# Hybrid trunk block: HGRN heads, differential attention, gated branches, output projection

A Trainium2 kernel in Tile, and a series of changes to it. Each change is traced through the code, then its result is given.

The kernel streams weight pieces of 2048 columns through `wraw`, splits each chunk into `hi` and `lo` tiles on ACT and DVE, and sums three matmuls per product in PSUM. Sixteen mixer units, eight gate units, eight branch units and four `out_unit` passes run through one `plan`. A piece of kind "P" uses eight plain block products, while kind "S" uses seven products in the Strassen-Winograd manner, with left-hand sums held in `sf` tiles from `sp` or `sp2` and banks `P1`, `p5`, `P6`, `P7` beside banks 0 to 3. Head and attention work is queued by `later` and issued by `step`, whose PE parts run only after pieces in `OPEN`, in `spare` banks. Semaphores are generated from the tile accesses, and a tile's slot is reused once the last access to the earlier tile is done.

## The inputs

The reference program's inputs, by name, type and shape:

~~~text
x: float32 [1, 256, 4096]
norm_w: float32 [1, 4096]
w_in: float32 [1, 4096, 24576]
lower_bound_table: float32 [2, 2048]
hgrn_norm_w: float32 [1, 128]
lambda_q1: float32 [1, 128]
lambda_k1: float32 [1, 128]
lambda_q2: float32 [1, 128]
lambda_k2: float32 [1, 128]
subln_w: float32 [1, 256]
w_branch_a: float32 [1, 2048, 4096]
w_branch_b: float32 [1, 2048, 4096]
w_out: float32 [1, 4096, 4096]
final_w: float32 [4096]
~~~

## The kernel

This version passes the check below.

~~~python
from collections import deque
from contextlib import ExitStack
import concourse.bass as bass
import concourse.tile as tile
from concourse import mybir
from concourse.masks import make_identity
from concourse._compat import with_exitstack
F32 = mybir.dt.float32
F32R = mybir.dt.float32r
AF = mybir.ActivationFunctionType
ALU = mybir.AluOpType
AX = mybir.AxisListType
PSUM = bass.MemoryType.PSUM
DRAM = bass.MemoryType.DRAM
P = 128
D = 4096
S = 256
KT = D // P
CHUNK = 64
NCH = S // CHUNK
HPG = 4
A_GROUPS = 4
A_HEADS = 16
B_HEADS = 8
BHPG = 2
NORM_EPS = 1e-6
SUBLN_EPS = 1e-5
NEG = -1e30
LAM_INIT = 0.2
SCALE = 128 ** -0.5
PIECE = 2048
LOAD_AHEAD = 3
HALF = PIECE // 2
SPLIT_AHEAD = 5
HEAD = 4
AHEAD = 100
@with_exitstack
def trunk_kernel(ctx, tc, xT, x, nw, w_mix, w_gate, w_branch, w_out, lbt, hnw, lamv, slw, fw, out):
    nc = tc.nc
    act, dve, pool, pe = nc.scalar, nc.vector, nc.gpsimd, nc.tensor
    const = ctx.enter_context(tc.tile_pool(name="const", bufs=1))
    uy = ctx.enter_context(tc.tile_pool(name="uy", bufs=8))
    wraw = ctx.enter_context(tc.tile_pool(name="wraw", bufs=3))
    whi = ctx.enter_context(tc.tile_pool(name="whi", bufs=6))
    wlo = ctx.enter_context(tc.tile_pool(name="wlo", bufs=6))
    sp = ctx.enter_context(tc.tile_pool(name="sp", bufs=6))
    gp = ctx.enter_context(tc.tile_pool(name="gp", bufs=5))
    psb = ctx.enter_context(tc.tile_pool(name="psb", bufs=1, space=PSUM))
    dram = ctx.enter_context(tc.tile_pool(name="dram", bufs=1, space=DRAM))
    def bank(b, names=(0, 1, 2, 3, "P1", "p5", "P6", "P7")):
        return psb.tile([P, 512], F32, name="ps_w", tag=f"b{names.index(b)}")
    def spare(shape, name):
        spare.at += 1
        return psb.tile(shape, F32, name=name, tag=f"b{(6, 7, 4, 5)[spare.at % 4]}")
    spare.at = -1
    def f32(ap):
        return ap.bitcast(F32)
    warm = const.tile([P, 1], F32, name="warm")
    dve.memset(warm, 0.0)
    act.activation(warm, warm, AF.Copy)
    idle = const.tile([P, 512], mybir.dt.bfloat16, name="idle")
    dve.memset(idle, 0.0)
    ps_idle = spare([P, 512], "ps_idle")
    for _ in range(10):
        pe.matmul(ps_idle, idle[:, :P], idle, start=True, stop=True)
    nw_sb = const.tile([P, KT], F32, name="nw_sb")
    pool.dma_start(nw_sb, nw)
    ident = const.tile([P, P], F32, name="ident")
    make_identity(nc, ident)
    ones = const.tile([P, P], F32, name="ones")
    pool.memset(ones, 1.0)
    eps_a = const.tile([P, 1], F32, name="eps_a")
    pool.memset(eps_a, NORM_EPS)
    eps_b = const.tile([P, 1], F32, name="eps_b")
    pool.memset(eps_b, SUBLN_EPS)
    class Stream:
        def __init__(self):
            self.src = []
            self.kind = []
            self.chunks = []
            self.first = []
            self.raw = {}
            self.split = {}
            self.loaded = 0
            self.done = 0
            self.ring = [(whi, wlo)]
            self.at = 0
            self.ahead = SPLIT_AHEAD
        def append(self, src, kind):
            i = len(self.src)
            self.src.append(src)
            self.kind.append(kind)
            self.first.append(len(self.chunks))
            self.chunks.extend((i, c) for c in range(4 if kind == "S" else 2))
        def load_to(self, n):
            while self.loaded < min(n, len(self.src)):
                i = self.loaded
                t = wraw.tile([P, PIECE], F32, name="w", tag="w")
                self.raw[i] = t
                self.loaded += 1
                if i > 1:
                    m = HALF if i < HEAD else PIECE
                    for c in range(0, PIECE, m):
                        self.load_part(i, c, m)
        def load_part(self, i, c, n):
            nc.sync.dma_start(self.raw[i][:, c : c + n], self.src[i][:, c : c + n])
        def tiles(self):
            a, b = self.ring[self.at % len(self.ring)]
            self.at += 1
            hi = a.tile([P, HALF], F32R, name="hi", tag="hi")
            lo = b.tile([P, HALF], F32R, name="lo", tag="lo")
            return hi, lo
        def sums(self, i):
            w = self.raw[i]
            t2 = w[:, 1536:2048]
            dve.tensor_tensor(t2, w[:, 0:512], t2, op=ALU.subtract)
            b = w[:, 512:1536].rearrange("p (a c) -> p a c", a=2)
            dve.tensor_tensor(b, b, t2.unsqueeze(1).to_broadcast([P, 2, 512]), op=ALU.subtract)
        def split_to(self, n):
            while self.done < min(n, len(self.chunks)):
                i, c = self.chunks[self.done]
                self.load_to(i + 1)
                hi, lo = self.tiles()
                with tc.high_priority(AHEAD):
                    o = c * HALF
                    if self.kind[i] == "S":
                        if c == 0:
                            w = self.raw[i]
                            dve.tensor_tensor(w[:, 0:512], w[:, 0:512], w[:, 512:1024], op=ALU.add)
                        if c == 2:
                            self.sums(i)
                        o = (1024, 0, 1536, 512)[c]
                    t = self.raw[i][:, o:]
                    w = 512 if c == 2 else HALF
                    m = HALF // 2 if i < HEAD // 2 else w
                    for k in range(0, w, m):
                        act.activation(hi[:, k : k + m], t[:, k : k + m], AF.Copy)
                        dve.tensor_tensor(lo[:, k : k + m], t[:, k : k + m], f32(hi[:, k : k + m]), op=ALU.subtract)
                if c == (3 if self.kind[i] == "S" else 1):
                    del self.raw[i]
                self.split[self.done] = (hi, lo)
                self.done += 1
        def take(self, i):
            for n in range(self.first[i], self.first[i] + (4 if self.kind[i] == "S" else 2)):
                self.split_to(n + self.ahead)
                yield self.split.pop(n)
    stream = Stream()
    u = [uy.tile([P, 4, 2, S], F32R, name="u", tag="uy") for _ in range(8)]
    def load_x(c, t, k=0, n=4, q=nc.sync):
        q.dma_start(t[:, k : k + n], xT[:, 4 * c + k : 4 * c + k + n, :])
    def split_u(c, t, ut, ks=range(4)):
        for k in ks:
            kt = 4 * c + k
            act.activation(ut[:, k, 0, :], t[:, k, :], AF.Copy, scale=nw_sb[:, kt : kt + 1])
            dve.scalar_tensor_tensor(
                ut[:, k, 1, :], t[:, k, :], nw_sb[:, kt : kt + 1], f32(ut[:, k, 0, :]),
                op0=ALU.mult, op1=ALU.subtract,
            )
    rstd = const.tile([P, 2], F32, name="rstd")
    rstd_bc = const.tile([P, S], F32, name="rstd_bc")
    ssq_x = const.tile([P, 2, 4], F32, name="ssq_x")
    def x_square(i, t):
        r, c = i // 4, i % 4
        nc.sync.dma_start(t, x[r * P : (r + 1) * P, c * 1024 : (c + 1) * 1024])
        act.activation(t, t, AF.Square, accum_out=ssq_x[:, r, c : c + 1])
    def x_rstd():
        ms = const.tile([P, 2], F32, name="ms")
        dve.tensor_reduce(ms, ssq_x, axis=AX.X, op=ALU.add)
        act.activation(ms, ms, AF.Sqrt, scale=1.0 / D, bias=eps_a)
        dve.reciprocal(rstd, ms)
        for t in range(2):
            dve.tensor_scalar(rstd_bc[:, t * P : (t + 1) * P], ident, rstd[:, t : t + 1], None, op0=ALU.mult)
    def x_rstd_bc():
        ps = spare([P, 512], "ps_r")
        pe.matmul(ps[:, :S], ones, rstd_bc, start=True, stop=True)
        act.activation(rstd_bc, ps[:, :S], AF.Copy)
    todo = deque()
    def later(f, pe_=False):
        todo.append((f, pe_))
    def step(n):
        for _ in range(2):
            if not todo or (todo[0][1] and n not in OPEN):
                return
            f, pe_ = todo.popleft()
            if f is not None:
                f()
            if not pe_:
                return
    OPEN = (14, 15, 0, 1, 2)
    plan = []
    def add(srcs, fn, kinds, post=None):
        for n, s in enumerate(srcs):
            stream.append(s, kinds[n])
            plan.append((n, fn, post))
    def run(upto):
        for i in range(run.at, upto):
            n, fn, post = plan[i]
            stream.load_to(i + LOAD_AHEAD)
            for c, (hi, lo) in enumerate(stream.take(i)):
                fn(n, c, hi, lo)
            if post:
                post(n)
            step(n)
        run.at = upto
    run.at = 0
    ORDER = ((0, 1), ("p5", "P1"), ("P6",), ("P7", 2))
    def block(t, n):
        return 2 * t + n
    def wide_unit(srcs, kinds, pf, sf, bank, final, post=None, tail=1, kt0=0, pre=None):
        last = len(srcs) - 1
        left = {}
        for kind in kinds:
            for b in (("P1", "p5", "P6", "P7", 0, 1, 2) if kind == "S" else (0, 0, 1, 1, 2, 2, 3, 3)):
                left[b] = left.get(b, 0) + 3
        mixed = "S" in kinds
        ps, sb, held, todo_b = {}, {}, {}, []
        def mm(b, uh, ul, wh, wl):
            if b not in ps:
                ps[b] = bank(b)
                first = True
            else:
                first = False
            for a, w in ((uh, wh), (uh, wl), (ul, wh)):
                left[b] -= 1
                pe.matmul(ps[b], a, w, start=first, stop=left[b] == 0)
                first = False
            if left[b] == 0:
                todo_b.append(b)
                with tc.high_priority(AHEAD):
                    flush()
        def flush():
            while True:
                for b in todo_b:
                    if b in (0, 1, 2, 3) and mixed and ("c", b) not in sb:
                        continue
                    break
                else:
                    return
                todo_b.remove(b)
                evict(b)
        def evict(b):
            if b in (0, 1, 2, 3):
                final(b // 2, b % 2, ps[b], sb.get(("c", b)))
                return
            t = sb[b] = gp.tile([P, 512], F32, name="ut", tag="gt")
            if b == "P1":
                act.activation(t, ps[b], AF.Copy)
                sb["c", 0] = t
            elif b == "p5":
                act.activation(t, ps[b], AF.Copy)
            elif b == "P6":
                dve.tensor_tensor(t, ps[b], sb["P1"], op=ALU.add)
            else:
                dve.tensor_tensor(t, ps[b], sb["P6"], op=ALU.add)
                sb["c", 2] = t
                dve.tensor_tensor(sb["P6"], sb["p5"], sb["P6"], op=ALU.subtract)
                sb["c", 1] = sb["P6"]
                dve.tensor_tensor(sb["p5"], sb["p5"], t, op=ALU.subtract)
                sb["c", 3] = sb["p5"]
        def plain(n, c, hi, lo, blocks):
            kt = kt0 + 2 * n + c
            for t, m in blocks:
                o = 512 * (m if c else 1 - m)
                uh, ul = (pf[kt // 4][:, kt % 4, a, t * P : (t + 1) * P] for a in range(2))
                mm(block(t, m), uh, ul, hi[:, o : o + 512], lo[:, o : o + 512])
        def fn(n, c, hi, lo):
            if pre and c == 0:
                pre(n)
            if kinds[n] == "S":
                for i, b in enumerate(ORDER[c]):
                    t = {"P1": (0, 0), 0: (0, 1), 2: (1, 1)}.get(b)
                    if t:
                        kt = kt0 + 2 * n + t[1]
                        uh, ul = (pf[kt // 4][:, kt % 4, a, t[0] * P : (t[0] + 1) * P] for a in range(2))
                    else:
                        s = {"p5": 0, "P6": 1, "P7": 2, 1: 3}[b]
                        uh, ul = (sf[kt0 // 2 + n][:, s, a, :] for a in range(2))
                    mm(b, uh, ul, hi[:, i * 512 : (i + 1) * 512], lo[:, i * 512 : (i + 1) * 512])
                return
            if n <= last - tail:
                plain(n, c, hi, lo, [(t, m if c else 1 - m) for t in range(2) for m in range(2)])
                return
            held[n, c] = hi, lo
            if n < last or c == 0:
                return
            for blocks in ([[(t, 1 - m)] for t in range(2) for m in range(2)] if tail == 1
                           else [[(0, 0), (0, 1)], [(1, 0)], [(1, 1)]]):
                for (k, c2), w in held.items():
                    plain(k, c2, *w, blocks)
        add(srcs, fn, kinds, post)
    PLAIN = ["P"] * 16
    def mix(n, s):
        return ["S" if i in s else "P" for i in range(n)]
    def gate_unit(q, kinds, sf, bank, post=None):
        def final(t, n, ps, g):
            if g is None:
                g = gp.tile([P, 512], F32, name="gt", tag="gt")
                act.activation(g, ps, AF.Sigmoid)
            else:
                dve.tensor_tensor(g, ps, g, op=ALU.add)
                act.activation(g, g, AF.Sigmoid)
            pool.dma_start(g_dram[2 * q + n][t], g)
        wide_unit([w_gate[q, n] for n in range(16)], kinds, u, sf, bank, final, post)
    def s_form(f):
        s = gp.tile([P, 4, P], F32, name="s", tag="gt")
        a11, a21, a12, a22 = (f[:, k, t * P : (t + 1) * P] for k in range(2) for t in range(2))
        dve.tensor_tensor(s[:, 0], a21, a22, op=ALU.add)
        dve.tensor_tensor(s[:, 1], s[:, 0], a11, op=ALU.subtract)
        dve.tensor_tensor(s[:, 2], a21, a11, op=ALU.subtract)
        dve.tensor_tensor(s[:, 3], a12, s[:, 1], op=ALU.subtract)
        t = s_pool().tile([P, 4, 2, P], F32R, name="sf", tag="sf")
        act.activation(t[:, :, 0, :], s, AF.Copy)
        dve.tensor_tensor(t[:, :, 1, :], s, f32(t[:, :, 0, :]), op=ALU.subtract)
        return t
    def p_form(ut, k, f):
        act.activation(ut[:, k : k + 2, 0, :], f, AF.Copy)
        dve.tensor_tensor(ut[:, k : k + 2, 1, :], f, f32(ut[:, k : k + 2, 0, :]), op=ALU.subtract)
    def joined(n):
        f = gp.tile([P, 2, S], F32, name="f", tag="gt")
        t, k = u[n // 2], 2 * (n % 2)
        dve.tensor_tensor(f, f32(t[:, k : k + 2, 0, :]), f32(t[:, k : k + 2, 1, :]), op=ALU.add)
        return f
    lb = const.tile([P, A_HEADS], F32, name="lb")
    oml = const.tile([P, A_HEADS], F32, name="oml")
    hnw_sb = const.tile([P, 1], F32, name="hnw_sb")
    slw_sb = const.tile([P, 2], F32, name="slw_sb")
    nlam = const.tile([P, 1], F32, name="nlam")
    cmask = const.tile([P, S], F32, name="cmask")
    o_dram = [dram.tile([P, 4, S], F32, name=f"o_dram{g}") for g in range(8)]
    g_dram = [[dram.tile([P, 512], F32, name=f"g_dram{b}_{t}") for t in range(2)] for b in range(16)]
    def tables():
        t2 = const.tile([P, 2, A_HEADS], F32, name="t2")
        nc.sync.dma_start(t2, lbt)
        nc.sync.dma_start(hnw_sb, hnw)
        nc.sync.dma_start(slw_sb, slw)
        lv = const.tile([P, 4], F32, name="lv")
        nc.sync.dma_start(lv, lamv)
        mxt = const.tile([P, A_HEADS], F32, name="mxt")
        dve.tensor_tensor(mxt, t2[:, 0, :], t2[:, 1, :], op=ALU.max)
        for r in range(2):
            dve.tensor_tensor(t2[:, r, :], t2[:, r, :], mxt, op=ALU.subtract)
        act.activation(t2, t2, AF.Exp)
        dve.tensor_tensor(mxt, t2[:, 0, :], t2[:, 1, :], op=ALU.add)
        dve.reciprocal(mxt, mxt)
        dve.tensor_tensor(lb, t2[:, 0, :], mxt, op=ALU.mult)
        dve.tensor_scalar(oml, lb, -1.0, 1.0, op0=ALU.mult, op1=ALU.add)
        pr = const.tile([P, 2], F32, name="pr")
        dve.tensor_tensor(pr, lv[:, 0:2], lv[:, 2:4], op=ALU.mult)
        ps = spare([P, 512], "ps_l")
        pe.matmul(ps[:, 0:2], ones, pr, start=True, stop=True)
        act.activation(pr, ps[:, 0:2], AF.Exp)
        dve.tensor_tensor(nlam, pr[:, 1:2], pr[:, 0:1], op=ALU.subtract)
        dve.tensor_scalar(nlam, nlam, LAM_INIT, None, op0=ALU.subtract)
        dve.tensor_scalar(slw_sb, slw_sb, 1.0 - LAM_INIT, None, op0=ALU.mult)
        pool.memset(cmask, 1.0)
        pool.memset(cmask.rearrange("p (c s) -> p c s", s=CHUNK)[:, :, 0:1], 0.0)
    SPLIT = (3, 5, 7, 9, 11, 13)
    SPLIT_G = (1, 3, 5, 6, 7, 9, 11, 13, 14)
    us = {}
    s_pools = [sp]
    def s_pool():
        s_pool.at += 1
        return s_pools[s_pool.at % len(s_pools)]
    s_pool.at = -1
    def u_norm(n):
        f = joined(n)
        dve.tensor_tensor(f, f, rstd_bc.unsqueeze(1).to_broadcast([P, 2, S]), op=ALU.mult)
        p_form(u[n // 2], 2 * (n % 2), f)
    def u_sums(which):
        def f(n):
            if n in which:
                us[n] = s_form(joined(n))
        return f
    def more_sums(n):
        if n == 0:
            s_pools[:] = [sp2]
        if n in SPLIT_G and n not in SPLIT:
            us[n] = s_form(joined(n))
    SPLIT_B = (3, 5)
    oh, ol, os = [], {}, {}
    def o_load(n):
        t = ol[n] = gp.tile([P, 2, S], F32, name="ol", tag="gt")
        nc.sync.dma_start(t, o_dram[n // 2][:, 2 * (n % 2) : 2 * (n % 2) + 2])
    def o_split(n):
        if n % 2 == 0:
            oh.append(uy.tile([P, 4, 2, S], F32R, name="oh", tag="uy"))
        f = ol.pop(n)
        p_form(oh[n // 2], 2 * (n % 2), f)
        if n % 8 in SPLIT_B:
            os[n] = s_form(f)
    def o_next(n):
        if n == 0:
            s_pools[:] = [sp]
        if n % 2:
            o_load(n - 1)
            o_load(n)
        if n > 1 and n % 2 == 0:
            o_split(n - 2)
            o_split(n - 1)
    def o_end():
        o_split(14)
        o_split(15)
    y, ys, yl = [], {}, {}
    y_dram = [dram.tile([P, 4, S], F32, name=f"y_dram{b}") for b in range(8)]
    def y_load(n):
        t = yl[n] = gp.tile([P, 2, S], F32, name="yl", tag="gt")
        pool.dma_start(t, y_dram[n // 2][:, 2 * (n % 2) : 2 * (n % 2) + 2])
    def y_split(n):
        if n % 2 == 0:
            y.append(uy.tile([P, 4, 2, S], F32R, name="y", tag="uy"))
        f = yl.pop(n)
        p_form(y[n // 2], 2 * (n % 2), f)
        if n in Y_SPLIT:
            ys[n] = s_form(f)
    Y_SPLIT = (0, 2, 4, 6, 8, 10, 12)
    def y_next(n):
        if n > 0:
            y_split(n - 1)
        y_load(n)
    def branch_unit(q):
        rows, g, merge = {}, {}, []
        def g_load(br):
            for n in range(2):
                for t in range(2):
                    gl = g[t, n] = op.tile([P, 512], F32, name="gl", tag=("fw", "xr")[n], bufs=2)
                    nc.sync.dma_start(gl, g_dram[8 * br + 2 * q + n][t])
        def gated(t, n, ps, c, dst):
            if c is not None:
                dve.tensor_tensor(c, ps, c, op=ALU.add)
                ps = c
            dve.tensor_tensor(dst, ps, g[t, n], op=ALU.mult)
        def a_final(t, n, ps, c):
            if n == 1:
                r = sp2.tile([P, 2, 512], F32, name="rows", tag="sf")
                rows[t, 0], rows[t, 1] = r[:, 0], r[:, 1]
            gated(t, n, ps, c, rows[t, n])
        def b_final(t, n, ps, c):
            gated(t, n, ps, c, g[t, n])
            merge.append((t, n))
            if len(merge) == 4:
                later(add_rows)
                for i in merge:
                    later(lambda i=i: turn(*i), True)
        def add_rows():
            for i in merge:
                dve.tensor_tensor(rows[i], rows[i], g[i], op=ALU.add)
        def turn(t, n):
            ps = spare([P, 4, P], "ps_y")
            for j in range(4):
                pe.transpose(ps[:, j], rows[t, n][:, j * P : (j + 1) * P], ident)
            yt = gp.tile([P, 4, P], F32, name="yt", tag="gt")
            act.activation(yt, ps, AF.Copy)
            pool.dma_start(y_dram[2 * q + n][:, :, t * P : (t + 1) * P], yt)
        def post(n):
            if n == 0:
                g_load(0)
                if q == 0:
                    o_end()
        def post_b(n):
            if n == 0:
                g_load(1)
            if q == 3:
                if n == 0:
                    s_pools[:] = [sp] * 6 + [sp2]
                    s_pool.at = -1
                y_next(n)
        wide_unit([w_branch[0, q, n] for n in range(8)], mix(8, SPLIT_B), oh, os, bank, a_final, post)
        wide_unit([w_branch[1, q, n] for n in range(8)], mix(8, SPLIT_B), oh, os, bank, b_final, post_b, kt0=16)
    ssq = const.tile([P, 2, 8], F32, name="ssq_h")
    before = const.tile([P, 2], F32, name="before")
    h_dram = [dram.tile([P, 2, 2, 512], F32, name=f"h_dram{b}") for b in range(3)]
    hb = {}
    last_rows = {}
    def out_rows(t, fwt):
        r = op.tile([P, 1], F32, name="r_h", tag="r_h", bufs=2)
        act.activation(r, ssq[:, t, 7:8], AF.Sqrt, scale=1.0 / D, bias=before[:, t : t + 1])
        dve.reciprocal(r, r)
        q = 0
        for n in (1, 0):
            hs = last_rows[t, n]
            dve.scalar_tensor_tensor(hs, hs, r, fwt[n], op0=ALU.mult, op1=ALU.mult)
            (nc.sync, act)[n].dma_start(out[t * P : (t + 1) * P, 3072 + 512 * n : 3584 + 512 * n], hs)
            hs = hb[1 - n][:, t * 1024 : (t + 1) * 1024]
            act.activation(hs, hs, AF.Copy, scale=r)
            nc.sync.dma_start(out[t * P : (t + 1) * P, 1024 * (1 - n) : 1024 * (2 - n)], hs)
        hs = hb[2][:, t * 1024 : (t + 1) * 1024]
        dve.tensor_scalar(hs, hs, r, None, op0=ALU.mult)
        act.dma_start(out[t * P : (t + 1) * P, 2048:3072], hs)
    def out_unit(q):
        xr, fwt = {}, {}
        def io():
            for m in range(2):
                b = 2 * q + m
                c = slice(b * 512, (b + 1) * 512)
                fwt[m] = op.tile([P, 512], F32, name="fwt", tag="fw", bufs=2)
                pool.dma_start(fwt[m], fw[None, c].to_broadcast([P, 512]))
        def io_x(t):
            for m in range(2):
                b = 2 * q + m
                xr[t, m] = op.tile([P, 512], F32, name="xr", tag="xr", bufs=2)
                nc.sync.dma_start(xr[t, m], x[t * P : (t + 1) * P, b * 512 : (b + 1) * 512])
        def final(t, n, ps, tile_):
            b = 2 * q + n
            xt = xr.pop((t, n))
            dve.tensor_tensor(tile_, ps, tile_, op=ALU.add)
            dve.tensor_tensor(tile_, tile_, xt, op=ALU.add)
            act.activation(xt, tile_, AF.Square, accum_out=ssq[:, t, b : b + 1])
            if q < 3:
                dve.tensor_tensor(tile_, tile_, fwt[n], op=ALU.mult)
                pool.dma_start(h_dram[q][:, t, n], tile_)
            else:
                last_rows[t, n] = tile_
                if n == 0:
                    dve.scalar_tensor_tensor(before[:, t : t + 1], ssq[:, t, 6:7], 1.0 / D, before[:, t : t + 1],
                                             op0=ALU.mult, op1=ALU.add)
                else:
                    out_rows(t, fwt)
            if t == 0 and not xr:
                io_x(1)
        def post(n):
            if n == 10:
                io()
                io_x(0)
            if q == 0:
                if n == 0:
                    y_split(7)
                if n < 4:
                    y_load(8 + n)
                if 0 < n < 5:
                    y_split(7 + n)
                if 6 <= n < 10:
                    y_load(6 + n)
                if 6 < n < 11:
                    y_split(5 + n)
            if q == 3:
                if n in (2, 4, 6):
                    i = n // 2 - 1
                    hb[i] = uy.tile([P, 2048], F32, name="hb", tag="uy")
                    pool.dma_start(hb[i], h_dram[i].rearrange("p t n c -> p (t n c)"))
                if n == 9:
                    dve.tensor_reduce(before, ssq[:, :, 0:6], axis=AX.X, op=ALU.add)
                    dve.tensor_scalar(before, before, 1.0 / D, NORM_EPS, op0=ALU.mult, op1=ALU.add)
        kinds = mix(16, Y_SPLIT if q else Y_SPLIT[4:])
        wide_unit([w_out[q, n] for n in range(16)], kinds, y, ys, bank, final, post, 3 if q == 3 else 1)
    def declare_rest():
        gate_unit(1, mix(16, SPLIT), us, bank, post=more_sums)
        for q in range(2, 7):
            gate_unit(q, mix(16, SPLIT_G), us, bank)
        gate_unit(7, PLAIN, None, bank, post=o_next)
        for q in range(4):
            branch_unit(q)
        for q in range(4):
            out_unit(q)
    with tc.tile_pool(name="tmp", bufs=1) as tmp:
        dist = tmp.tile([P, S], F32, name="dist")
        def big(tag):
            return tmp.tile([P, 4, S], F32, name=tag, tag=tag)
        def fl(t):
            return t.rearrange("p a s -> p (a s)")
        def rows(t):
            return fl(t).rearrange("p (t c) -> p t c", t=2)
        def finish(T, seg, eps, scale, slot):
            n = 1024 // seg
            o, ss, g = T["o"], T["ss"], T["g"]
            def stats():
                act.activation(ss, ss, AF.Sqrt, scale=1.0 / seg, bias=eps)
                dve.reciprocal(ss, ss)
            def gate():
                sg = big("s2")
                act.activation(fl(sg), fl(g), AF.Sigmoid)
                dve.tensor_tensor(fl(sg), fl(sg), fl(g), op=ALU.mult)
                T["silu"] = sg
            def apply():
                for i in range(n):
                    c = slice(i * seg, (i + 1) * seg)
                    dve.scalar_tensor_tensor(fl(o)[:, c], fl(o)[:, c], ss[:, i : i + 1], fl(T["silu"])[:, c],
                                             op0=ALU.mult, op1=ALU.mult)
            def turn():
                oT = big("s1")
                for tb in range(2):
                    ps = spare([P, 4, P], "ps_t")
                    for j in range(4):
                        pe.transpose(ps[:, j], rows(o)[:, tb, j * P : (j + 1) * P], ident)
                    c = slice(tb * P, (tb + 1) * P)
                    if len(scale) == 1:
                        act.activation(oT[:, :, c], ps, AF.Copy, scale=scale[0])
                    else:
                        for i in range(2):
                            act.activation(oT[:, i::2, c], ps[:, i::2], AF.Copy, scale=scale[i])
                pool.dma_start(o_dram[slot], oT)
            later(stats)
            later(gate)
            later(apply)
            later(turn, True)
        unit = iter(range(16))
        def mixer_unit(final, pre=None, turned=None):
            m = next(unit)
            kinds = PLAIN if m < 3 else mix(16, SPLIT)
            post = (None, u_norm, u_sums(SPLIT))[m] if m < 3 else None
            scale = m < 2
            def fin(t, n, ps, tile_):
                dst = final(t, n, tile_)
                if tile_ is not None:
                    dve.tensor_tensor(dst, ps, tile_, op=ALU.add)
                elif scale:
                    act.activation(dst, ps, AF.Copy, scale=rstd[:, t : t + 1])
                else:
                    act.activation(dst, ps, AF.Copy)
                if turned:
                    later(lambda: turned(t, n, dst), True)
            wide_unit([w_mix[m, n] for n in range(16)], kinds, u, us, bank, fin, post, pre=pre)
        def channel_rows(t, n, tile_):
            return gp.tile([P, 512], F32, name="pr", tag="gt") if tile_ is None else tile_
        def transposed(r):
            ps = spare([P, 4, P], "ps_q")
            for j in range(4):
                pe.transpose(ps[:, j], r[:, j * P : (j + 1) * P], ident)
            return ps
        def rows_unit(T, then):
            def final(t, n, tile_):
                if "gv"[n] not in T:
                    T["gv"[n]] = big("gv"[n])
                if t == 1 and n == 0:
                    for f in then:
                        later(*f)
                return rows(T["gv"[n]])[:, t]
            mixer_unit(final)
        def hgrn_group(g):
            T = {}
            heads = slice(g * HPG, (g + 1) * HPG)
            def chunks(t):
                return t.rearrange("p h (c s) -> p h c s", s=CHUNK)
            def turned(t, n, r):
                c = slice(t * P, (t + 1) * P)
                if "z" not in T:
                    T["z"], T["q"], T["sg"] = big("z"), big("q"), big("s1")
                ps = transposed(r)
                if n == 0:
                    act.activation(T["sg"][:, :, c], ps, AF.Sigmoid)
                    act.activation(T["z"][:, :, c], ps, AF.Sigmoid, scale=-1.0)
                else:
                    act.activation(T["q"][:, :, c], ps, AF.Copy)
                if (t, n) == (1, 0):
                    for f in (s1b, s1c, s1d, s2):
                        later(f)
                    for tb in range(3):
                        later(score(tb), True)
            def s1b():
                z, sg = T["z"], T["sg"]
                b = big("s2")
                for h in range(HPG):
                    H = g * HPG + h
                    act.activation(z[:, h], z[:, h], AF.Copy, scale=oml[:, H : H + 1])
                    act.activation(sg[:, h], sg[:, h], AF.Ln, scale=oml[:, H : H + 1], bias=lb[:, H : H + 1])
                    dve.tensor_tensor_scan(b[:, h], cmask, sg[:, h], 0.0, op0=ALU.mult, op1=ALU.add)
                T["b"] = b
            def s1c():
                b, b4, sg = T["b"], chunks(T["b"]), T["sg"]
                bl = tmp.tile([P, HPG, NCH, 1], F32, name="bl", tag="bl")
                dec = tmp.tile([P, HPG, NCH, 1], F32, name="dec", tag="dec")
                dve.tensor_copy(bl, b4[:, :, :, CHUNK - 1 : CHUNK])
                act.activation(dec, bl, AF.Exp)
                dve.tensor_tensor(b4[:, :, 0::2], b4[:, :, 0::2], bl[:, :, 0::2].to_broadcast([P, HPG, 2, CHUNK]), op=ALU.subtract)
                act.activation(fl(sg), fl(b), AF.Exp, scale=-1.0)
                act.activation(fl(b), fl(b), AF.Exp)
                T["dec"] = dec
            def s1d():
                dve.tensor_tensor(T["z"], T["z"], T["sg"], op=ALU.mult)
            def s2():
                qm, km, dec = T["q"], T["z"], T["dec"]
                dve.tensor_tensor(qm, qm, T["b"], op=ALU.mult)
                x = fl(T["b"]).rearrange("p (x h c) -> p x h c", x=2, h=HPG)
                dve.tensor_tensor(x[:, 0], km[:, :, 0:P], dec[:, :, 1].to_broadcast([P, HPG, P]), op=ALU.mult)
                dve.tensor_tensor(x[:, 1], qm[:, :, P:S], dec[:, :, 2].to_broadcast([P, HPG, P]), op=ALU.mult)
                T["x"] = x
            def score(tb):
                def f():
                    if tb == 0:
                        s = fl(big("s1")).rearrange("p (t h c) -> p t h c", t=2, h=HPG)
                        T["sc"] = s[:, 0], s[:, 1], T["x"][:, 0]
                    sc = T["sc"][tb]
                    c = slice(tb * P, (tb + 1) * P)
                    k, q = (T["x"][:, 0], T["x"][:, 1]) if tb == 2 else (T["z"][:, :, c], T["q"][:, :, c])
                    ps = spare([P, HPG, P], "ps_sc")
                    for h in range(HPG):
                        pe.matmul(ps[:, h], k[:, h], q[:, h], start=True, stop=True)
                    act.activation(sc, ps, AF.Copy)
                    if tb < 2:
                        pool.affine_select(sc, sc, pattern=[[0, HPG], [1, P]], base=0,
                                           channel_multiplier=-1, compare_op=ALU.is_ge, fill=0.0)
                return f
            def pv(tb):
                def f():
                    if tb == 0:
                        T["o"] = big("z")
                        T["ss"] = tmp.tile([P, 1024 // P], F32, name="ss", tag="ss", bufs=2)
                    sc, v = T["sc"], rows(T["v"])
                    ps = spare([P, HPG, P], "ps_o")
                    for h in range(HPG):
                        c = slice(h * P, (h + 1) * P)
                        pe.matmul(ps[:, h], sc[tb][:, h], v[:, tb, c], start=True, stop=(tb == 0))
                        if tb:
                            pe.matmul(ps[:, h], sc[2][:, h], v[:, 0, c], start=False, stop=True)
                    pf = ps.rearrange("p h c -> p (h c)")
                    o = rows(T["o"])[:, tb]
                    for h in range(HPG):
                        i = tb * HPG + h
                        act.activation(o[:, h * P : (h + 1) * P], ps[:, h], AF.Square, accum_out=T["ss"][:, i : i + 1])
                    act.activation(o, pf, AF.Copy)
                return f
            def end():
                finish(T, P, eps_a, [hnw_sb[:, 0:1]], g)
            def pre(n):
                c = (n + 1) // 2
                if n % 2 and c < 8:
                    if c < 6:
                        xt[c + 2] = big(XTAG[(c + 2) % 4])
                        load_x(c + 2, xt[c + 2])
                    split_u(c, xt.pop(c), u[c])
            mixer_unit(channel_rows, pre if g == 0 else None, turned)
            if g == 0:
                stream.load_to(2)
                load_x(0, xt[0], 0, 1)
                stream.load_part(0, 0, 512)
                stream.load_part(0, 512, 512)
                load_x(0, xt[0], 1, 1)
                stream.load_part(0, 1024, 1024)
                load_x(0, xt[0], 2, 2)
                for k in range(2):
                    stream.load_part(1, 1024 * k, 1024)
                load_x(1, xt[1])
                load_x(2, xt[2])
                split_u(0, xt.pop(0), u[0])
            rows_unit(T, [(pv(0), True), (pv(1), True), (end,)])
        def attn_group(g):
            T = {}
            def turned(t, n, r):
                if "q" not in T:
                    T["q"], T["k"] = big("q"), big("z")
                act.activation(T["qk"[n]][:, :, t * P : (t + 1) * P], transposed(r), AF.Copy)
                if (t, n) == (1, 0):
                    for f in (soft(0), soft(1), transp(0), transp(1)):
                        later(f, True)
            def soft(hh):
                def f():
                    H = g * BHPG + hh
                    q, k = T["q"], T["k"]
                    bias = tmp.tile([P, S], F32, name="bias", tag="bias")
                    slope = 2.0 ** (-8.0 * (H + 1.0) / B_HEADS)
                    dve.tensor_scalar(bias, dist, -slope, None, op0=ALU.mult)
                    pool.affine_select(bias[:, P:S], bias[:, P:S], pattern=[[-1, P]], base=0,
                                       channel_multiplier=1, compare_op=ALU.is_ge, fill=NEG)
                    ee = fl(big(("s1", "s2")[hh]))
                    e0 = ee[:, :256].rearrange("p (i s) -> p i s", i=2)
                    e1 = ee[:, 256:768].rearrange("p (i s) -> p i s", i=2)
                    for qb, e in ((0, e0), (1, e1)):
                        n = P * (qb + 1)
                        ps = spare([P, 512], "ps_s2")
                        p3 = ps[:, : 2 * n].rearrange("p (i s) -> p i s", i=2)
                        for i in range(2):
                            pe.matmul(p3[:, i], q[:, 2 * hh + i, qb * P : (qb + 1) * P], k[:, 2 * hh + i, 0:n],
                                      start=True, stop=True)
                        bb = bias[:, S - n : S]
                        for i in range(2):
                            dve.scalar_tensor_tensor(e[:, i], p3[:, i], SCALE, bb, op0=ALU.mult, op1=ALU.add)
                        nm = tmp.tile([P, 2], F32, name="nm", tag="nm", bufs=4)
                        sm = tmp.tile([P, 2], F32, name="sm", tag="sm", bufs=4)
                        dve.tensor_reduce(nm, e, axis=AX.X, op=ALU.max, negate=True)
                        for i in range(2):
                            act.activation(e[:, i], e[:, i], AF.Exp, bias=nm[:, i : i + 1], accum_out=sm[:, i : i + 1])
                        dve.reciprocal(sm, sm)
                        dve.tensor_tensor(sm[:, 1:2], sm[:, 1:2], nlam, op=ALU.mult)
                        dve.tensor_scalar(e[:, 1], e[:, 1], sm[:, 1:2], None, op0=ALU.mult)
                        dve.scalar_tensor_tensor(e[:, 0], e[:, 0], sm[:, 0:1], e[:, 1], op0=ALU.mult, op1=ALU.add)
                    T["e", hh] = (e0, e1)
                return f
            def transp(hh):
                def f():
                    e0, e1 = T["e", hh]
                    ps = spare([P, 512], "ps_at")
                    pe.transpose(ps[:, 0:P], e0[:, 0, :], ident)
                    pe.transpose(ps[:, P:S], e1[:, 0, 0:P], ident)
                    pe.transpose(ps[:, S : S + P], e1[:, 0, P:S], ident)
                    if hh == 0:
                        T["aq"] = fl(big("q"))
                    aT = T["aq"][:, hh * 384 : (hh + 1) * 384]
                    act.activation(aT, ps[:, : 3 * P], AF.Copy)
                    T["aT", hh] = aT
                return f
            def pv(hh):
                def f():
                    if hh == 0:
                        T["o"] = big("z")
                        T["ss"] = tmp.tile([P, 1024 // 256], F32, name="ss", tag="ss", bufs=2)
                    aT, v = T["aT", hh], rows(T["v"])
                    c = slice(hh * 256, (hh + 1) * 256)
                    ps = spare([P, 2, 256], "ps_pv")
                    pe.matmul(ps[:, 0], aT[:, 0:P], v[:, 0, c], start=True, stop=True)
                    pe.matmul(ps[:, 1], aT[:, P:S], v[:, 0, c], start=True, stop=False)
                    pe.matmul(ps[:, 1], aT[:, S : S + P], v[:, 1, c], start=False, stop=True)
                    o = rows(T["o"])[:, :, c]
                    for t in range(2):
                        i = 2 * t + hh
                        act.activation(o[:, t], ps[:, t], AF.Square, accum_out=T["ss"][:, i : i + 1])
                    act.activation(o, ps, AF.Copy)
                return f
            def end():
                finish(T, 256, eps_b, [slw_sb[:, 0:1], slw_sb[:, 1:2]], 4 + g)
            mixer_unit(channel_rows, turned=turned)
            rows_unit(T, [(pv(0), True), (pv(1), True), (end,)])
        pool.iota(dist, pattern=[[-1, S]], base=P, channel_multiplier=1, allow_small_or_imprecise_dtypes=True)
        XTAG = ("g", "v", "s1", "s2")
        xt = {c: big(XTAG[c]) for c in range(3)}
        for f in [None, None, tables, None] + [lambda i=i: x_square(i, big("zq"[i % 2])) for i in range(8)] + [x_rstd]:
            later(f)
        later(x_rstd_bc, True)
        for g in range(A_GROUPS):
            hgrn_group(g)
        for g in range(4):
            attn_group(g)
        gate_unit(0, mix(16, SPLIT), us, bank)
        end_of_mixers = len(plan)
        declare_rest()
        run(end_of_mixers)
        while todo:
            f, _ = todo.popleft()
            if f is not None:
                f()
    whi2 = ctx.enter_context(tc.tile_pool(name="whi2", bufs=1))
    wlo2 = ctx.enter_context(tc.tile_pool(name="wlo2", bufs=1))
    sp2 = ctx.enter_context(tc.tile_pool(name="sp2", bufs=3))
    op = ctx.enter_context(tc.tile_pool(name="op", bufs=2))
    stream.ring = [(whi, wlo)] * 6 + [(whi2, wlo2)]
    stream.at = 0
    stream.ahead = 5
    run(len(plan))
_OUT = (S, D)
def _wide(w):
    k, n = w.shape
    w = w.reshape(k // 256, 2, P, n // 1024, 2, 512).transpose(3, 0, 2, 1, 4, 5).reshape(n // 1024, k // 256, P, 4, 512)
    return w[:, :, :, [1, 0, 2, 3]].reshape(n // 1024, k // 256, P, PIECE)
def kernel(x, norm_w, w_in, lower_bound_table, hgrn_norm_w, lambda_q1, lambda_k1,
           lambda_q2, lambda_k2, subln_w, w_branch_a, w_branch_b, w_out, final_w):
    import numpy as np
    import concourse.bacc as bacc
    from concourse.bass_utils import run_bass_kernel_spmd
    a = {n: np.asarray(v) for n, v in dict(
        x=x, norm_w=norm_w, w_in=w_in, lbt=lower_bound_table, hnw=hgrn_norm_w, lq1=lambda_q1, lk1=lambda_k1,
        lq2=lambda_q2, lk2=lambda_k2, slw=subln_w, wa=w_branch_a, wb=w_branch_b, wo=w_out, fw=final_w).items()}
    w = a["w_in"][0]
    c = [0, 2048, 4096, 6144, 8192, 10240, 12288, 14336, 16384, 20480, 24576]
    aq, af, ai, ag, bq, bk, bv, bg, ga, gb = (w[:, c[i] : c[i + 1]] for i in range(10))
    mix = []
    for pairs in (((af, aq), (ag, ai)), ((bq, bk), (bg, bv))):
        for g in range(4):
            mix += [[t[:, g * 512 : (g + 1) * 512] for t in p] for p in pairs]
    ins = {
        "xT": a["x"][0].T.reshape(KT, P, S).transpose(1, 0, 2),
        "x": a["x"][0],
        "nw": a["norm_w"][0].reshape(KT, P).T,
        "w_mix": np.concatenate([_wide(np.concatenate(t, axis=1)) for t in mix]),
        "w_gate": np.concatenate([_wide(ga), _wide(gb)]),
        "w_branch": np.stack([_wide(a["wa"][0]), _wide(a["wb"][0])]),
        "w_out": _wide(a["wo"][0]),
        "lbt": a["lbt"].reshape(2, A_HEADS, P).transpose(2, 0, 1),
        "hnw": a["hnw"].reshape(P, 1),
        "lamv": np.concatenate([a[n] for n in ("lq1", "lq2", "lk1", "lk2")]).T,
        "slw": a["slw"].reshape(2, P).T,
        "fw": a["fw"],
    }
    ins = {n: np.ascontiguousarray(v) for n, v in ins.items()}
    nc = bacc.Bacc("TRN2", target_bir_lowering=False, num_devices=1)
    aps = [nc.dram_tensor(f"in_{n}", v.shape, mybir.dt.from_np(v.dtype), kind="ExternalInput").ap() for n, v in ins.items()]
    o = nc.dram_tensor("out_0", _OUT, F32, kind="ExternalOutput").ap()
    with tile.TileContext(nc) as tc:
        trunk_kernel(tc, *aps, o)
    r = run_bass_kernel_spmd(nc, [{f"in_{n}": v for n, v in ins.items()}], core_ids=[0])
    return r.results[0]["out_0"].reshape(1, S, D)
~~~

## The check

Each version is built for the chip and then run in the instruction-level simulator with its race detector on. The run must end, and the outputs must be finite and agree with the reference within bounds. A version can fail by a data race (a PSUM bank conflict among them), a semaphore race, a deadlock, NaN or inf, wrong values, a read of memory that it has not written, or a refusal by the build. The simulator fills memory that was never written with NaN and refuses most reads of bytes that still belong to an earlier tile. Tile gives a tile its slot at its first write; tiles of one tag take their slots in the order in which the code first writes them, while other ready work may be reordered; a deadlock over slots is found when the kernel is built.

## Change 1, to the kernel above

~~~diff
--- before.py
+++ after.py
@@ -43,7 +43,7 @@
     wraw = ctx.enter_context(tc.tile_pool(name="wraw", bufs=3))
     whi = ctx.enter_context(tc.tile_pool(name="whi", bufs=6))
     wlo = ctx.enter_context(tc.tile_pool(name="wlo", bufs=6))
-    sp = ctx.enter_context(tc.tile_pool(name="sp", bufs=6))
+    sp = ctx.enter_context(tc.tile_pool(name="sp", bufs=7))
     gp = ctx.enter_context(tc.tile_pool(name="gp", bufs=5))
     psb = ctx.enter_context(tc.tile_pool(name="psb", bufs=1, space=PSUM))
     dram = ctx.enter_context(tc.tile_pool(name="dram", bufs=1, space=DRAM))
@@ -354,8 +354,8 @@
         dve.tensor_scalar(slw_sb, slw_sb, 1.0 - LAM_INIT, None, op0=ALU.mult)
         pool.memset(cmask, 1.0)
         pool.memset(cmask.rearrange("p (c s) -> p c s", s=CHUNK)[:, :, 0:1], 0.0)
-    SPLIT = (3, 5, 7, 9, 11, 13)
-    SPLIT_G = (1, 3, 5, 6, 7, 9, 11, 13, 14)
+    SPLIT = (4, 6, 7, 9, 10, 12, 13)
+    SPLIT_G = (2, 4, 6, 7, 9, 10, 12, 13, 14)
     us = {}
     s_pools = [sp]
     def s_pool():
@@ -461,7 +461,7 @@
                 g_load(1)
             if q == 3:
                 if n == 0:
-                    s_pools[:] = [sp] * 6 + [sp2]
+                    s_pools[:] = [sp]
                     s_pool.at = -1
                 y_next(n)
         wide_unit([w_branch[0, q, n] for n in range(8)], mix(8, SPLIT_B), oh, os, bank, a_final, post)
~~~

The change gives `sp` a seventh buffer, moves the split positions to seven in `SPLIT` and nine in `SPLIT_G`, and draws every `ys` tile from `sp`. Two things are to be checked: whether the enlarged `sp` still fits in SBUF beside the pools of each phase, and whether the seven `us` tiles, and later the seven `ys` tiles, each find an `sp` slot whose earlier tile has had its last read.

An `sp` tile is `[P, 4, 2, P]` of four-byte elements, 4 KiB a partition, so seven buffers take 28 KiB. With `uy` at 64, `wraw`, `whi` and `wlo` at 24 each, `gp` at 10 and `const` under 5, the lasting pools need less than 179 KiB. `tmp` adds under 27. After it closes, `whi2`, `wlo2`, `sp2` and `op` add 4 + 4 + 12 + 8 KiB and a few bytes. Both phases stay below the 208 KiB that the Trainium skill gives as usable on its page "SBUF — State Buffer".

Mixer unit 2, counted from 0, forms the seven `us` tiles into an empty `sp`. Gate unit 6 reads them last; positions 2 and 14 go to `sp2`. The four `os` tiles are formed in gate unit 7, after those reads.

When the last second-branch unit runs, `os[3]` and `os[5]` are finished, which leaves five slots for `ys[0]`, `ys[2]`, `ys[4]`, `ys[6]` and `ys[8]`. Pieces 3 and 5 of that unit release `os[11]` and `os[13]` for `ys[10]` and `ys[12]`. No release waits on a `ys` tile.

Verdict: it passes the check.

Result: the version passed the check.

## Change 2, to the kernel above

~~~diff
--- before.py
+++ after.py
@@ -368,7 +368,8 @@
         p_form(u[n // 2], 2 * (n % 2), f)
     def u_sums(which):
         def f(n):
-            if n in which:
+            n = n + 5 if n + 5 in which[2:] else n
+            if n in which and n not in us:
                 us[n] = s_form(joined(n))
         return f
     def more_sums(n):
@@ -376,7 +377,7 @@
             s_pools[:] = [sp2]
         if n in SPLIT_G and n not in SPLIT:
             us[n] = s_form(joined(n))
-    SPLIT_B = (3, 5)
+    SPLIT_B = (2, 4, 6)
     oh, ol, os = [], {}, {}
     def o_load(n):
         t = ol[n] = gp.tile([P, 2, S], F32, name="ol", tag="gt")
@@ -465,7 +466,7 @@
                     s_pool.at = -1
                 y_next(n)
         wide_unit([w_branch[0, q, n] for n in range(8)], mix(8, SPLIT_B), oh, os, bank, a_final, post)
-        wide_unit([w_branch[1, q, n] for n in range(8)], mix(8, SPLIT_B), oh, os, bank, b_final, post_b, kt0=16)
+        wide_unit([w_branch[1, q, n] for n in range(8)], mix(8, SPLIT_B[: 2 if q == 3 else 3]), oh, os, bank, b_final, post_b, kt0=16)
     ssq = const.tile([P, 2, 8], F32, name="ssq_h")
     before = const.tile([P, 2], F32, name="before")
     h_dram = [dram.tile([P, 2, 2, 512], F32, name=f"h_dram{b}") for b in range(3)]
@@ -595,7 +596,7 @@
         unit = iter(range(16))
         def mixer_unit(final, pre=None, turned=None):
             m = next(unit)
-            kinds = PLAIN if m < 3 else mix(16, SPLIT)
+            kinds = PLAIN if m < 2 else mix(16, SPLIT[2:] if m == 2 else SPLIT)
             post = (None, u_norm, u_sums(SPLIT))[m] if m < 3 else None
             scale = m < 2
             def fin(t, n, ps, tile_):
~~~

The change runs the third mixer unit with four split pieces, forms their `us` tiles earlier, and widens `SPLIT_B` to three positions, except in the last second-branch unit. Two things are to be checked: whether each `us` tile is formed once, before the first matmul that reads it, and whether the six `os` tiles release their `sp` slots in time for the `ys` tiles.

`which[2:]` is (7, 9, 11, 13), so the posts of pieces 2, 4, 6 and 8 in mixer unit 2 form `us[7]`, `us[9]`, `us[11]` and `us[13]`. The posts of pieces 3 and 5 form `us[3]` and `us[5]`. At 7, 9, 11 and 13 the test `n not in us` skips a second forming. Unit 2 splits exactly those four pieces, so each tile exists five pieces before its first matmul, and `u_norm` finished with `u` in unit 1. Six tiles take the six slots of `sp`.

`SPLIT_B` now makes `os[2]`, `os[4]`, `os[6]`, `os[10]`, `os[12]` and `os[14]`, formed after gate unit 6 has read `us` for the last time. The first three are last read by the first-branch unit of `q == 3`. `os[14]` is last read at `q == 2`, since the last second-branch unit splits only pieces 2 and 4.

Four slots are thus free for `ys[0]`, `ys[2]`, `ys[4]` and `ys[6]`, formed after its pieces 1, 3, 5 and 7. `os[10]` and `os[12]` then give way to `ys[8]` and `ys[10]` in out unit 0, and `ys[12]` goes to `sp2`.

Verdict: it passes the check.

Result: the version passed the check.

## Change 3, to the kernel above

~~~diff
--- before.py
+++ after.py
@@ -31,7 +31,7 @@
 PIECE = 2048
 LOAD_AHEAD = 3
 HALF = PIECE // 2
-SPLIT_AHEAD = 5
+SPLIT_AHEAD = 3
 HEAD = 4
 AHEAD = 100
 @with_exitstack
@@ -41,8 +41,9 @@
     const = ctx.enter_context(tc.tile_pool(name="const", bufs=1))
     uy = ctx.enter_context(tc.tile_pool(name="uy", bufs=8))
     wraw = ctx.enter_context(tc.tile_pool(name="wraw", bufs=3))
-    whi = ctx.enter_context(tc.tile_pool(name="whi", bufs=6))
-    wlo = ctx.enter_context(tc.tile_pool(name="wlo", bufs=6))
+    whi = ctx.enter_context(tc.tile_pool(name="whi", bufs=5))
+    wlo = ctx.enter_context(tc.tile_pool(name="wlo", bufs=5))
+    wt = ctx.enter_context(tc.tile_pool(name="wt", bufs=1))
     sp = ctx.enter_context(tc.tile_pool(name="sp", bufs=6))
     gp = ctx.enter_context(tc.tile_pool(name="gp", bufs=5))
     psb = ctx.enter_context(tc.tile_pool(name="psb", bufs=1, space=PSUM))
~~~

The change lowers `SPLIT_AHEAD` to three, cuts `whi` and `wlo` to five buffers each, and opens a pool `wt` that nothing uses. Two things are to be checked: whether the six chunks held at the end of the last `out_unit` get slots together from `whi`, `wlo`, `whi2` and `wlo2`, and whether `stream.ahead = 5` with the unchanged `stream.ring` leaves every split a slot that can be freed.

The last `out_unit` has `tail` 3, so pieces 13, 14 and 15, all "P", keep two chunks each in `held`: six. `whi` has five slots and `whi2` one, so for the six to have slots together exactly one of them must fall on `whi2`, which the ring picks at `at % 7 == 6`. With `ahead` 3, the first run ends two chunks into gate unit 1. From the start of gate unit 1 the plan has 44 + 250 + 32 + 160 + 38 + 138 = 662 chunks, so 660 `tiles` calls follow the reset to 0. The last six are calls 654 to 659, with remainders 3, 4, 5, 6, 0, 1. Five go to `whi` and one to `whi2`; `wlo` and `wlo2` match them.

With `stream.ahead = 5`, `take` has asked for chunks n to n + 4 when it yields chunk n. A split without a slot waits for matmuls of an earlier chunk, and of the split tiles those read only their own `hi` and `lo`. Units with `tail` 1 join just the two chunks of the last piece. Every such wait therefore points backward and ends. `wt` creates no tile.

Verdict: it passes the check.

Result: the version passed the check.

## Change 4, on top of change 3

~~~diff
--- before.py
+++ after.py
@@ -355,8 +355,8 @@
         dve.tensor_scalar(slw_sb, slw_sb, 1.0 - LAM_INIT, None, op0=ALU.mult)
         pool.memset(cmask, 1.0)
         pool.memset(cmask.rearrange("p (c s) -> p c s", s=CHUNK)[:, :, 0:1], 0.0)
-    SPLIT = (3, 5, 7, 9, 11, 13)
-    SPLIT_G = (1, 3, 5, 6, 7, 9, 11, 13, 14)
+    SPLIT = (4, 6, 7, 9, 10, 12, 13)
+    SPLIT_G = (2, 4, 6, 7, 9, 10, 12, 13, 14)
     us = {}
     s_pools = [sp]
     def s_pool():
@@ -462,7 +462,7 @@
                 g_load(1)
             if q == 3:
                 if n == 0:
-                    s_pools[:] = [sp] * 6 + [sp2]
+                    s_pools[:] = [sp]
                     s_pool.at = -1
                 y_next(n)
         wide_unit([w_branch[0, q, n] for n in range(8)], mix(8, SPLIT_B), oh, os, bank, a_final, post)
~~~

The change moves the split positions to seven in `SPLIT` and nine in `SPLIT_G`, and draws every `ys` tile from `sp`, which has six buffers. Two things are to be checked: whether the `us` tiles of `SPLIT` can all hold `sp` slots while the mixer and gate units read them, and whether the `ys` tiles can all do so during the `out_unit` passes.

`u_sums(SPLIT)` forms one `us` tile for each of 4, 6, 7, 9, 10, 12 and 13 during mixer unit 2, all from `sp`, which has six buffers. Mixer units 3 to 15 and gate units 0 to 6 read all of them, so the first six keep their slots until gate unit 6. At n = 13 `s_form` needs a seventh slot for its first write, and there is none.

Piece 13 of mixer unit 3 multiplies `us[13]` into `p5`, whose sum has six of its seven pieces and cannot be evicted. That PSUM tag has one slot. The next reader of `us[4]`, piece 4 of mixer unit 4, needs a new `p5` tile in it. So `us[13]` waits for a slot, the slot for unit 4 and all later readers, unit 4 for the bank, and the bank for `us[13]`.

The `ys` tiles hold a second fault of the same kind: seven tiles of `Y_SPLIT`, six slots, every one read until out unit 3. Mixer unit 2 comes before any branch or out unit, so the shortage of `us` slots is met first.

Verdict: it deadlocks.

Result: the version deadlocked.

~~~text
DeadlockException: Deadlock detected!
Tile bias_6547 (needed by I-6548, InstTensorScalarPtr from kernel.py::751) is waiting for a slot of tag 'bias' (without tag= or offset=, a tile's tag is its name) of pool 'tmp' (bufs=1); all of that tag's slots are held by bias_6513.
Tile sf_2203 (needed by I-2204, InstActivation from kernel.py::313) is waiting for a slot of tag 'sf' (without tag= or offset=, a tile's tag is its name) of pool 'sp' (bufs=6); all of that tag's slots are held by sf_1837, sf_1915, sf_1959, sf_2037, sf_2081, sf_2159.
Tile ps_sc_2934 (needed by I-2935, InstMatmult from kernel.py::687) is waiting for a slot of tag 'b4' of pool 'psb' (bufs=1); all of that tag's slots are held by ps_w_2509.
[cut]
~~~

## Change 5, to the kernel above

~~~diff
--- before.py
+++ after.py
@@ -138,6 +138,7 @@
                         dve.tensor_tensor(lo[:, k : k + m], t[:, k : k + m], f32(hi[:, k : k + m]), op=ALU.subtract)
                 if c == (3 if self.kind[i] == "S" else 1):
                     del self.raw[i]
+                    self.raw.pop((i, "T"), None)
                 self.split[self.done] = (hi, lo)
                 self.done += 1
         def take(self, i):
@@ -203,7 +204,7 @@
             step(n)
         run.at = upto
     run.at = 0
-    ORDER = ((0, 1), ("p5", "P1"), ("P6",), ("P7", 2))
+    ORDER = (("p5", "P1"), (0, 1), ("P6",), ("P7", 2))
     def block(t, n):
         return 2 * t + n
     def wide_unit(srcs, kinds, pf, sf, bank, final, post=None, tail=1, kt0=0, pre=None):
~~~

The change swaps the first two entries of `ORDER`, which names the banks fed by each chunk of a split piece, and adds a `raw.pop` of a `(i, "T")` key. Two things are to be checked: whether each chunk's columns, set by the offsets in `split_to`, still meet the banks and left operands that need them, and whether the added `raw.pop` leaves every live entry of `raw` in place.

`_wide` lays a piece out as quarters (k0,n1), (k0,n0), (k1,n0), (k1,n1). In `split_to`, `o = (1024, 0, 1536, 512)[c]` is unchanged: chunk 0 carries (k1,n0) and (k1,n1), and chunk 1 carries the sum (k0,n1) + (k0,n0) followed by (k0,n0). `fn` takes the left operand from the bank's name and the columns from the place in `ORDER[c]`.

With the new order, chunk 0 sends (k1,n0) to `p5` and (k1,n1) to `P1`, whose left operand is the k0 tile of token block 0. Chunk 1 sends the sum to bank 0, whose left operand is the k1 tile. `evict` makes `P1` the addend `("c", 0)` of bank 0, so that block becomes A11·B22 + A12·(B12 + B11) in place of A11·B11 + A12·B21.

`raw` is filled only by `self.raw[i] = t` under integer keys; the pop of `(i, "T")` finds nothing and returns its default. Chunks 0 and 1 are both 1024 wide and `left` still counts down, so the program ends with finite sums of mismatched products in every "S" piece, `w_out` included.

Verdict: it gives wrong values.

Result: the version gave wrong values.

~~~text
output 0 (1, 256, 4096): relative error 1.357e+00 (under 2e-2 is asked for); farthest at (0, 226, 3653): 13.988066673278809 for -8.251508712768555
~~~

## Change 6, on top of change 1

~~~diff
--- before.py
+++ after.py
@@ -373,7 +373,7 @@
         return f
     def more_sums(n):
         if n == 0:
-            s_pools[:] = [sp2]
+            s_pools[:] = [sp2] * 3
         if n in SPLIT_G and n not in SPLIT:
             us[n] = s_form(joined(n))
     SPLIT_B = (3, 5)
@@ -461,7 +461,7 @@
                 g_load(1)
             if q == 3:
                 if n == 0:
-                    s_pools[:] = [sp]
+                    s_pools[:] = [sp] * 6 + [sp2]
                     s_pool.at = -1
                 y_next(n)
         wide_unit([w_branch[0, q, n] for n in range(8)], mix(8, SPLIT_B), oh, os, bank, a_final, post)
~~~

The change writes the `sp2` list in `more_sums` as three equal entries and gives the `ys` tiles six turns of `sp` followed by one of `sp2`. Two things are to be checked: whether the seventh `ys` tile finds an `sp2` slot no longer needed by `us` or `rows` tiles, and whether `s_pool` selects the intended pool at each call given the list lengths and `s_pool.at`.

The `sp2` tiles in order are `us[2]` and `us[14]`, two `rows` tiles for each of the four `branch_unit` calls, then `ys[12]`. Gate unit 6 reads the two `us` tiles last. The `rows` of one `q` are last read by `turn`, which `step` issues two at a time after pieces 0 and 1 of the following unit. The next pair is written by `a_final` after that unit's piece 7, so two `rows` are live at most among three slots. `y_split(12)` follows piece 7 of out unit 0, after the final turns, and none of these reads needs a `ys` tile. `ys[12]` gets its slot before piece 12 uses it.

`s_pool` indexes by `s_pool.at` modulo the list length. `[sp]` and `[sp2] * 3` hold one pool each, so any index is right: seven `us` tiles go to the seven slots of `sp`, two to `sp2`, and four `os` tiles to `sp`. After the reset to -1, the calls for 0, 2, 4, 6, 8 and 10 get indices 0 to 5, all `sp`, and 12 gets index 6, `sp2`. `a_final` names `sp2` directly and does not move the counter.

Verdict: it passes the check.

Result: the version passed the check.
